# A change to a kernel

A Trainium2 kernel in raw Bass. Each change is traced through the code before it is run; then its result is given, and at the end why.

## The inputs

From the reference program:

~~~python
D_MODEL = 1024
BATCH = 1
SEQ = 256
DEPTH = 1
RWKV_HEADS = 8
RWKV_HD = 64
RWKV_W = RWKV_HEADS * RWKV_HD
DECAY_LORA = 64
ICLR_LORA = 64
VRES_LORA = 32
GATE_LORA = 128
LNX_EPS = 64e-5
SB_HEADS = 8
SB_HD = 64
SB_W = SB_HEADS * SB_HD
SB_BLOCK = 128
MEM_LEN = 256
MEM_HEADS = 4
MEM_HD = 128
MEM_W = MEM_HEADS * MEM_HD
N_BRANCH = 3
BRANCH_W = 512
D_FF = 2816
CONV_W = 3
NORM_EPS = 1e-6
RWKV_SPLITS = (RWKV_W, RWKV_W, RWKV_W, DECAY_LORA, ICLR_LORA, GATE_LORA)
RWKV_COLS = sum(RWKV_SPLITS)
IN_COLS = RWKV_COLS + 3 * SB_W + MEM_W + N_BRANCH * D_MODEL
DEPTH_2 = 2
N_A = DEPTH_2 // 2
N_B = DEPTH_2 - N_A
M_HEADS = 4
M_DQK = 128
M_DV = D_MODEL // M_HEADS
M_CHUNK = 64
M_SPLITS = [M_HEADS * M_DQK, 2 * M_HEADS * M_DQK, 2 * M_HEADS * M_DQK + M_HEADS * M_DV,
            2 * M_HEADS * M_DQK + 2 * M_HEADS * M_DV, 2 * M_HEADS * M_DQK + 2 * M_HEADS * M_DV + M_HEADS]
M_IN = 2 * M_HEADS * M_DQK + 2 * M_HEADS * M_DV + 2 * M_HEADS
A_HEADS = 8
MOBA_TOPK = 3
def setup_inputs(seed=0):
    out = dict(first_inputs(seed))
    for name, value in second_inputs(seed + 1).items():
        if name != "x":
            out[name + "_2"] = value
    return out
def setup_inputs(seed=0):
    import zlib
    import numpy as np
    out = dict(_drawn_inputs(seed))
    spreads = {}
    factors = {'decay_w2': 6.812,
     'iclr_a0': 4.123,
     'k_k': 4.18,
     'k_a': 2.86,
     'lnx_g': 3.355,
     'lnx_b': 8.0,
     'sb_q_norm_g': 6.12,
     'sb_k_norm_g': 5.764,
     'mem_norm_g': 8.0,
     'mem_q_norm_g': 8.0,
     'mem_k_norm_g': 8.0,
     'conv_b': 3.658,
     'a_h_norm_2': 5.182,
     'kv_norm_2': 8.0,
     'k_norm_2': 8.0,
     'b_norm_2': 8.0,
     'b_q_norm_2': 8.0,
     'f_conv_b_2': 6.134}
    for name, (base, spread) in spreads.items():
        noise = np.random.default_rng([zlib.crc32(name.encode()), seed]).standard_normal(out[name].shape)
        drawn = base * np.exp(spread * noise) if base else spread * noise
        out[name] = __import__('jax').numpy.asarray(drawn.astype(out[name].dtype))
    for name, factor in factors.items():
        out[name] = (out[name] * factor).astype(out[name].dtype)
    return out
~~~

## The kernel

This version passes the check below. Parts that the changes do not touch are left out, as marked.

~~~python
from contextlib import ExitStack
import concourse.bass as bass
from concourse import mybir
import numpy as np
F32 = mybir.dt.float32
F32R = mybir.dt.float32r
ALU = mybir.AluOpType
ACT = mybir.ActivationFunctionType
AX = mybir.AxisListType
P = 128
T = 256
TT = T // P
D = 1024
KD = D // P
FF = 2816
KF = FF // P
# ... lines 17 to 28 left out
for _f in range(3):
    PARAMS += [(f"cw{_f}", 3 * 2 * KF), (f"cb{_f}", 2 * KF)]
PCOL, _at = {}, 0
for _n, _k in PARAMS:
    PCOL[_n] = _at
    _at += _k
NPAR = _at
# ... lines 36 to 107 left out
SLOT_END = slot_ends()
# ... lines 109 to 133 left out
def program(nc, ins, out):
    ctx = ExitStack()
    with ctx:
        sems = {}
        def sem(name):
            if name not in sems:
                sems[name] = ctx.enter_context(nc.semaphore(name))
            return sems[name]
        psA = [ctx.enter_context(nc.psum_tensor(f"psA{i}", [P, 512], F32)) for i in range(4)]
# ... lines 143 to 155 left out
        def freed(name):
            return free(name), unit[name][1] // 4 + 1
# ... lines 158 to 160 left out
        arena = ctx.enter_context(nc.sbuf_tensor("arena", [P, int(MID * KB)], F32))
        arena2 = ctx.enter_context(nc.sbuf_tensor("arena2", [P, int((ARENA - MID) * KB)], F32))
# ... lines 163 to 168 left out
        def view(kb, c, n, off=0):
            at = int(kb * KB) + off
            half = int(MID * KB)
            assert at >= half or at + c * n <= half
            v = arena[:, at:at + c * n] if at < half else arena2[:, at - half:at - half + c * n]
            return v.rearrange("p (c n) -> p c n", c=c) if c > 1 else v
# ... lines 175 to 177 left out
        par = view(57.75, 1, NPAR)
        assert NCON1 <= 9.75 * KB and NPAR <= 2.75 * KB
        small = view(60.5, 1, 128)
        rstd = view(61, 1, T)
        wgate = view(62, KD, 8)
        HH = view(62.5, KD, T)
        HL = view(70.5, KD, T)
        base = 78.5
# ... lines 186 to 189 left out
        r0 = base + 26
# ... lines 191 to 207 left out
        z0 = r0 + 40
        z1 = z0 + 16
# ... lines 210 to 230 left out
        xT = view(z1 + 32, KD, T)
        mg = view(z1, KD, T)
        mgH = view(z1 + 8, KD, T)
        AH = view(r0, KF, T)
        AL = view(r0 + 22, KF, T)
        acc = view(z0 + 4, 2, 512)
# ... lines 237 to 242 stand in the diff
        og = view(base + 16, KD, T)
        rowLF = view(base + 24, 1, T)
        rowF = view(base + 25, 1, T)
        rowG = view(base + 26, 1, T)
        rowM2 = view(base + 27, 1, 2 * T)
        rowT = view(base + 29, 1, T)
        EM = view(base + 30, 2, T)
        ET = view(base + 32, 2, 384)
        SS = view(base + 35, 2, 384)
        dn = view(base + 38, 2, T)
        hr = view(base + 40, KD, T)
# ... lines 254 to 261 stand in the diff
        ao = view(base + 34, KD, T)
        aoH = view(base + 74, KD, T)
        con2 = view(z1 + 24, 1, NCON - NCON1)
        asq = {"q": view(base + 42, KD, T), "k": view(z1, KD, T)}
# ... lines 266 to 274 left out
        def pcol(name, i=0, rows=P):
            return par[0:rows, PCOL[name] + i:PCOL[name] + i + 1]
        ident, ones, bones = cst("ident"), cst("ones"), cst("bones")
        eps6, epsln = con1[:, CCOL["eps"][0]:CCOL["eps"][0] + 1], con1[:, CCOL["eps"][0] + 1:CCOL["eps"][0] + 2]
        omm = small[:, 0:14]
        PRE = SLOT_END["mv1"] + 3
        UPS = KF
        def fr(ap):
            first = ap.tensor.name == arena.name
            row = int(MID * KB) if first else int((ARENA - MID) * KB)
            part_, at = ap.offset // row, ap.offset % row + (0 if first else int(MID * KB))
            for (a, b), place in zip(places, rounded):
                if a * KB <= at < b * KB:
                    w = int((b - a) * KB)
                    return bass.AP(tensor=place, offset=part_ * w + at - int(a * KB),
                                   ap=[[w, ap.ap[0][1]]] + [list(x) for x in ap.ap[1:]])
            raise AssertionError(at / KB)
        def rd(ap):
            return fr(ap).bitcast(F32)
        def bc(ap, n):
# ... lines 295 to 303 stand in the diff
            for j in range(UPS % 4):
                body(UPS // 4, j)
        block = ctx.enter_context(nc.Block())
        @block.sync
        def _(sp):
            sp.dma_start(xT, ins["x"]).then_inc(sem("ld_x"), 16)
# ... lines 310 to 321 left out
            ready(sp, "x_final", 4)
            sp.dma_start(out, xT).then_inc(sem("stored"), 16)
            sp.wait_ge(sem("stored"), 16)
# ... lines 325 to 332 stand in the diff
                return ins_
            def weights(n):
                s, b = state["slot"], state["blk"]
                if b == 0:
                    pe.wait_ge(sem("w_rest"), s + 1)
                    state["inc"] = s > 0
                state["blk"] = b + n
                if state["blk"] == SLOT:
# ... lines 341 to 350 stand in the diff
            def open_(name):
                r, i = unit[name]
                assert state[r] == i, (name, i, state[r])
                state[r] += 1
                if i >= 4:
                    pe.wait_ge(free(name), i // 4)
                return bank(name)
            def close(ins_, name):
                ins_.then_inc(full(name)[0], 1)
            def project(names, src, wait=None, nk=KD):
                for n, name in enumerate(names):
                    o = open_(name)
                    for m in range(2):
                        for k in range(nk):
                            w = weights(1)
                            if wait and n == 0 and m == 0:
# ... lines 367 to 372 stand in the diff
                    w = weights(4)
                    if wait:
                        pe.wait_ge(sem(wait), k + 1)
                    for t in range(TT):
                        last = mm3(o[t][:, :], w, part(src, slice(0, P), k, slice(t * P, (t + 1) * P)),
# ... lines 378 to 386 stand in the diff
            def reduce_pairs(names, lhs, src, s, n0=0):
                for u, name in enumerate(names):
                    o = open_(name)
# ... lines 390 to 392 left out
            H, M = (HH, HL), (memH, memT)
# ... lines 394 to 587 left out
            for m in range(KD):
                for n in ORDER:
# ... lines 590 to 595 left out
                    for k in range(W4):
                        last = mm3(o[:, T:2 * T], weights(1), part((YH, ys), slice(0, P), n * W4 + k),
                                   k == 0, k == W4 - 1)
                    close(last, name)
# ... lines 600 to 606 stand in the diff
                    ai = a0 + j
                    pe.wait_ge(sem(f"freeA{ai % 4}"), i + ai // 4)
                    for m in range(2):
                        s = s0 + 2 * j + m
# ... lines 611 to 624 stand in the diff
                    o = open_(name)
                    for m in range(2):
                        for k in range(KF):
                            w = weights(1)
                            if u == 0 and m == 0:
                                ready(pe, "act_ready", f * UPS + k + 1)
                            last = mm3(o[:, m * T:(m + 1) * T], w, part((AH, AL), slice(0, P), k),
# ... lines 632 to 640 stand in the diff
            for n in range(2):
                for k in range(KD):
                    for x in H:
                        last = mm(o[0:4, n * T:(n + 1) * T], wgate[:, k, 4 * n:4 * n + 4], rd(x[:, k, :]),
# ... lines 645 to 652 left out
            for h in range(4):
# ... lines 654 to 658 left out
                if h == 0:
                    pe.wait_ge(*freed("lk1"))
# ... lines 661 to 675 left out
            for u in range(2):
# ... lines 677 to 680 left out
                        last = mm(o[:, m * T:(m + 1) * T], ones, sq2[:, 4 * u + 2 * m + e, :], e == 0, e == 1)
                close(last, f"hn{u}")
# ... lines 683 to 691 stand in the diff
            def rotate(x, src, n0):
                for u in range(4):
                    o = open_(f"b{x}r{u}")
# ... lines 695 to 729 left out
        def _(act):
            own = [0]
            def step(ins_):
                own[0] += 1
                ins_.then_inc(sem("act_step"), 1)
                act.wait_ge(sem("act_step"), own[0])
            def split_one(s, use):
                act.wait_ge(sem(f"w{s % RING}"), use * 16)
                A(fr(upper[s % HRING]), ring[s % RING], ACT.Copy).then_inc(sem("w_upper"), 1)
            def split_to(end):
                while split[0] < min(end, nslots):
                    s = split[0]
                    if s >= HRING:
                        ready(act, "slots_used", s - HRING + 1)
                    split_one(s, s // RING + 1)
                    split[0] += 1
            split, nslots = [0], ins["w"].shape[0]
            def take(name):
                if name in SLOT_END:
                    split_to(SLOT_END[name] + 2)
                act.wait_ge(*full(name))
                return bank(name)
            def upper_of(tag, src, dst, n=KD, w=1):
                for k in range(n):
                    ready(act, f"{tag}_f", k + 1)
                    A(fr(dst[:, k * w:(k + 1) * w, :]), src[:, k * w:(k + 1) * w, :], ACT.Copy)\
                        .then_inc(sem(f"{tag}_upper"), 1)
            def release(ins_, name):
                ins_.then_inc(free(name), 1)
            def A(o, i, f, **kw):
                return nc.scalar.activation(o, i, f, **kw)
            def rms(tag, name, src, sq, sd):
# ... lines 762 to 767 stand in the diff
                              scale=1.0 / n), name)
                for u, name in enumerate(names):
                    act.wait_ge(*freed(name))
                    c = dst[:, 2 * u:2 * u + 2, :]
                    A(c, c, ACT.Exp, scale=-0.5).then_inc(sem(s), 1)
            act.dma_start(memT, ins["mem"]).then_inc(sem("ld_mem"), 16)
            act.dma_start(par, ins["par"]).then_inc(sem("ld_par"), 16)
# ... lines 775 to 794 left out
            def copy2(name, dst):
                release(A(dst, take(name)[:, :], ACT.Copy), name)
# ... lines 797 to 820 left out
            A(LC, LC, ACT.Exp, scale=DECAY).then_inc(sem("decays"), 1)
            A(SG, SG, ACT.Exp, scale=-DECAY).then_inc(sem("decays"), 1)
# ... lines 823 to 833 left out
            for f in range(2):
# ... lines 835 to 839 left out
                A(eb[:, hs, :], eb[:, hs, :], ACT.Ln, bias=1.0).then_inc(sem("sb_ln"), 1)
# ... lines 841 to 843 left out
            for c in range(4):
                o = take(f"so{c}")
                A(ys[0:64, 4 + c, :], o[0:64, 0:T], ACT.Copy).then_inc(sem("act_aux"), 1)
                release(A(ys[64:128, 4 + c, :], o[64:128, T:2 * T], ACT.Copy), f"so{c}")
            def mem_exp(h):
                ready(act, "mem_max", h + 1)
                o = take(f"ms{h}")
                for t in range(TT):
                    last = A(mP[:, h % 2, t * T:(t + 1) * T], o[:, t * T:(t + 1) * T], ACT.Exp,
                             bias=small[:, 24 + 2 * h + t:25 + 2 * h + t], scale=P ** -0.5,
# ... lines 854 to 863 left out
            for t in range(TT):
                for n, name in enumerate("vbka"):
                    name = f"tr{t}.{name}"
                    release(A(tok[:, 4 * t + n, :], take(name)[:, :], ACT.Copy,
                              scale=-1.0 if n == 3 else 1.0), name)
# ... lines 869 to 877 left out
            A(fr(YH[:, 4:12, :]), ys[:, 4:12, :], ACT.Copy).then_inc(sem("ys_upper"), 1)
            for c in range(4):
                o = take(f"y{c}")
                A(YT[0:64, c, :], o[0:64, 0:T], ACT.Copy).then_inc(sem("act_aux"), 1)
                release(A(YT[64:128, c, :], o[64:128, T:2 * T], ACT.Copy), f"y{c}")
            for u in range(2):
                release(A(YQ[:, 2 * u:2 * u + 2, :], take(f"var{u}")[:, :], ACT.Sqrt, bias=epsln,
                          scale=1.0 / 64), f"var{u}")
            ready(act, "ys")
            A(fr(YH[:, 0:4, :]), ys[:, 0:4, :], ACT.Copy).then_inc(sem("ys_upper"), 1)
            act.dma_start(xT, ins["x"]).then_inc(sem("ld_x2"), 16)
            def merged_upper(m):
                ready(act, "merged", m + 1)
                A(fr(mgH[:, m, :]), mg[:, m, :], ACT.Copy).then_inc(sem("merged_upper"), 1)
            for i in range(KD * 3):
                name = f"br{i // 3}.{ORDER[i % 3]}"
                if i >= 2:
                    act.wait_ge(*freed(f"br{(i - 2) // 3}.{ORDER[(i - 2) % 3]}"))
                A(sgm[:, i % 2, :], take(name)[:, 0:T], ACT.Sigmoid).then_inc(sem("gate"), 1)
# ... lines 897 to 920 stand in the diff
                        A(acc[:, j % 2, m * T:(m + 1) * T], psA[ai % 4][:, m * T:(m + 1) * T], ACT.Identity,
                          scale=par[:, bass.ds(cc, 1)], bias=par[:, bass.ds(cb, 1)])\
                            .then_inc(sem("tap2"), 1)
                    for s in (s0 + 2 * j + 4, s0 + 2 * j + 5):
                        ready(act, "slots_used", i * 8 + (s - HRING + 1))
# ... lines 926 to 945 stand in the diff
            ready(act, "f_row")
            step(A(rowT[0:4, :], rowLF[0:4, :], ACT.Abs))
            step(A(rowT[0:4, :], rowT[0:4, :], ACT.Exp, scale=-1.0))
            A(rowT[0:4, :], rowT[0:4, :], ACT.Ln, bias=1.0).then_inc(sem("f_ln"), 1)
# ... lines 950 to 953 left out
            A(small[:, 96:97], small[:, 88:89], ACT.Copy).then_inc(free("gcol"), 1)
            for h in range(4):
                ready(act, "e_in", h + 1)
                step(A(ET[:, h % 2, 0:T], ET[:, h % 2, 0:T], ACT.Exp, scale=-1.0, bias=small[:, 88 + h:89 + h]))
                A(ET[:, h % 2, T:T + P], ET[:, h % 2, T:T + P], ACT.Exp, scale=-1.0,
                  bias=small[:, 92 + h:93 + h]).then_inc(sem("e_out"), 1)
                if h >= 2:
                    ready(act, "l_den", h - 1)
                release(A(EM[:, h % 2, :], take(f"mb{h}")[:, T:2 * T], ACT.Exp, scale=-1.0), f"mb{h}")
                A(dn[:, h % 2, :], take(f"dn{h}")[:, 0:T], ACT.Abs).then_inc(free(f"dn{h}"), 1)
            for u in range(2):
# ... lines 965 to 980 stand in the diff
            copies(["bv00", "bv01"], [av[:, t, 0:512] for t in range(TT)])
            inverse_root([f"bkn{u}" for u in range(4)], asq["k"], P, "a_inv")
            copies(["bv10", "bv11"], [av[:, t, 512:1024] for t in range(TT)])
            split_to(SLOT_END["bv11"] + 3)
            def a_exp(h):
# ... lines 986 to 988 left out
                for t in range(TT):
                    s = slice(t * P, 3 * P if t else P)
                    last = A(aP[:, h % 3, s], aS[:, h % 3, s], ACT.Exp,
                             bias=small[:, 56 + 2 * h + t:57 + 2 * h + t], scale=P ** -0.5,
# ... lines 993 to 996 left out
            for h in range(8):
                if h < 6:
                    a_exp(h + 2)
                release(A(aPT[:, h % 2, :], take(f"at{h}")[:, 0:384], ACT.Copy), f"at{h}")
# ... lines 1001 to 1007 stand in the diff
        def _(pool):
            def mul(o, a, b):
                return nc.gpsimd.tensor_tensor(o, a, b, ALU.mult)
            def rest_of(tag, x, upper_, done, n=KD, w=1):
                for k in range(n):
                    ready(pool, f"{tag}_upper", k + 1)
                    c = slice(k * w, (k + 1) * w)
                    nc.gpsimd.tensor_tensor(fr(x[:, c, :]), x[:, c, :], rd(upper_[:, c, :]), ALU.subtract)\
                        .then_inc(sem(done), 1)
# ... lines 1017 to 1019 left out
            for u in range(2):
                s = slice(2 * u, 2 * u + 2)
                mul(BN[:, s, :], K1[:, s, :], K1[:, s, :]).then_inc(sem("kk_sq"), 1)
            ready(pool, "cum", 4)
            pool.wait_ge(*freed("dl1"))
            nc.gpsimd.tensor_tensor(SG, LC, SG, ALU.subtract).then_inc(sem("cum_prev"), 1)
            for n, (src, dst, names, s) in enumerate(((sbqk, sqs, ("sq0", "sq1", "sk0", "sk1"), "sb_sq"),
                                                      (mqk, sqm, ("mq0", "mq1", "mk0", "mk1"), "mem_sq"))):
                pool.wait_ge(*freed("mv1"))
                for u, name in enumerate(names):
                    pool.wait_ge(*freed(name))
                    c = slice(2 * u, 2 * u + 2)
                    mul(dst[:, c, :], src[:, c, :], src[:, c, :]).then_inc(sem(s), 1)
            ready(pool, "fm", 3)
            nc.gpsimd.memset(SG, 0.0).then_inc(sem("zeros"), 1)
            nc.gpsimd.memset(view(r0 + 28, 1, 512), 0.0).then_inc(sem("zeros"), 1)
            for g in range(4):
                pool.wait_ge(*freed(f"qd{4 * g + 3}"))
                v = quad[:, 4 * g:4 * g + 4, 0:P]
                nc.gpsimd.tensor_tensor(v, v, bc(ident, 4), ALU.add).then_inc(sem("LT"), 1)
            for u in range(2):
# ... lines 1041 to 1047 stand in the diff
                    n0 = u * 2 + f * UPS * 2
                    hi, hr_, lr_ = [x[:, bass.ds(u, 1), :].rearrange("p a n -> p (a n)")
                                    for x in (rd(AH), fr(AH), fr(AL))]
                    ready(pool, "silu", u + (f * UPS + 1))
                    mul(gv[:, j % 2, :], sil[:, j % 2, :], acc[:, j % 2, T:2 * T])\
                        .then_inc(sem("act_part"), 1)
                    ready(pool, "act_part", n0 + 1)
                    nc.gpsimd.tensor_copy(hr_, gv[:, j % 2, :]).then_inc(sem("act_part"), 1)
# ... lines 1056 to 1071 stand in the diff
                    pool.wait_ge(*freed(f"b{x}{u}"))
                    s = slice(2 * u, 2 * u + 2)
                    mul(asq[x][:, s, :], src[:, s, :], src[:, s, :]).then_inc(sem("a_sq"), 1)
                for u in range(4):
                    ready(pool, "a_n", n0 + u + 1)
# ... lines 1077 to 1083 stand in the diff
            def mark(ins_):
                own[0] += 1
                ins_.then_inc(sem("dve_step"), 1)
            def settle():
                dve.wait_ge(sem("dve_step"), own[0])
            def step(ins_):
                mark(ins_)
                settle()
# ... lines 1092 to 1095 left out
            def split_to(end):
                while split[0] < min(end, nslots):
                    split_one(split[0], split[0] + 1)
                    split[0] += 1
# ... lines 1100 to 1102 left out
            def take(name):
                if name in SLOT_END:
                    split_to(SLOT_END[name] + 2)
                dve.wait_ge(*full(name))
                return bank(name)
            def release(ins_, name):
                ins_.then_inc(free(name), 1)
            V = nc.vector
            def tt(o, a, b, op):
                return V.tensor_tensor(o, a, b, op)
            def stt(o, a, s, b, op0, op1):
                return V.scalar_tensor_tensor(out=o, in0=a, scalar=s, in1=b, op0=op0, op1=op1)
# ... lines 1115 to 1121 stand in the diff
            V.tensor_scalar(omm, par[:, PCOL["mu"]:PCOL["mu"] + 14], -1.0, 1.0, ALU.mult, ALU.add)\
                .then_inc(sem("omm"), 1)
            dve.wait_ge(sem("ld_x"), 16)
# ... lines 1125 to 1163 left out
            tt(AR[:, 4:8, :], r_, GG, ALU.mult).then_inc(sem("fm"), 1)
            pump()
            settle()
            tt(K1, K1, LC, ALU.mult).then_inc(sem("fm"), 1)
# ... lines 1168 to 1177 left out
            tt(LC, KM, LC, ALU.mult).then_inc(sem("fm"), 1)
            V.memset(small[:, 120:121], 0.0).then_inc(sem("bonus_in"), 1)
            V.memset(small[:, 121:122], 0.0).then_inc(sem("bonus_in"), 1)
# ... lines 1181 to 1197 left out
            for f in range(2):
# ... lines 1199 to 1201 left out
                stt(eb[:, hs, :], zb[:, hs, :], 0.0, eb[:, hs, :], ALU.max, ALU.add).then_inc(sem("sb_sp"), 1)
# ... lines 1203 to 1249 left out
            tt(fr(ys[:, 4:12, :]), ys[:, 4:12, :], rd(YH[:, 4:12, :]), ALU.subtract).then_inc(sem("ys_split"), 1)
            ready(dve, "zeros", 2)
            for q in range(4):
# ... lines 1253 to 1259 left out
                if q < 3:
                    o = take(f"st{q}").rearrange("p (c n) -> p c n", c=4)
                    for r in (0, 64):
# ... lines 1263 to 1265 left out
                        src = o[rs, :, rs]
                        if q:
                            step(tt(d, src, ST[q][rs, :, rs], ALU.add))
                            src = d
# ... lines 1270 to 1273 left out
                    if q:
                        V.memset(small[:, 122:123], 0.0).then_inc(free(f"st{q}"), 1)
                    else:
                        dve.wait_ge(*freed("st0"))
                    V.memset(small[:, 123:124], 0.0).then_inc(sem("state"), 1)
# ... lines 1279 to 1291 left out
            tt(ys[:, 0:4, :], YT, GT, ALU.mult).then_inc(sem("ys"), 1)
            ready(dve, "ys_upper", 2)
            tt(fr(ys[:, 0:4, :]), ys[:, 0:4, :], rd(YH[:, 0:4, :]), ALU.subtract).then_inc(sem("ys_split"), 1)
            def merged_rest(m):
                ready(dve, "merged_upper", m + 1)
                tt(fr(mg[:, m, :]), mg[:, m, :], rd(mgH[:, m, :]), ALU.subtract).then_inc(sem("merged_rest"), 1)
            for m in range(KD):
                for n in range(3):
# ... lines 1300 to 1311 left out
                    if n == 1:
                        step(tt(mg[:, m, :], mg[:, m, :], prod, ALU.add))
                    else:
# ... lines 1315 to 1356 stand in the diff
            settle()
            release(V.tensor_scalar(rowLF[0:4, :], o[0:4, T:2 * T], pcol("bf", 0, 4), None, ALU.add), "gt")
            dve.wait_ge(*freed("gt"))
            V.memset(small[:, 119:120], 0.0).then_inc(sem("f_row"), 1)
# ... lines 1361 to 1363 left out
            tt(rowG[0:4, :], rowG[0:4, :], rowF[0:4, :], ALU.subtract).then_inc(sem("g_row"), 1)
            ready(dve, "g_row")
            step(V.tensor_tensor_scan(rowM2[0:4, 0:T], cst("one", 4), rowG[0:4, :], 0.0, ALU.mult, ALU.max))
            tt(rowM2[0:4, T:2 * T], rowM2[0:4, 0:T], rowF[0:4, :], ALU.add).then_inc(sem("m_row"), 1)
            split_to(SLOT_END["lo3"] + 3)
            for h in range(4):
# ... lines 1370 to 1374 left out
                tt(ET[:, h % 2, T:T + P], o[:, P:T], cst("posI")[:, 0:P], ALU.add).then_inc(sem("e_in"), 1)
# ... lines 1376 to 1381 left out
                V.reciprocal(d, d).then_inc(sem("l_den"), 1)
                ready(dve, "l_den", h + 1)
                o = take(f"nm{h}")
                for e in range(2):
                    tt(hr[:, 2 * h + e, :], o[:, e * T:(e + 1) * T], d, ALU.mult).then_inc(sem("l_hr"), 1)
                ready(dve, "l_hr", 2 * h + 2)
                V.memset(small[:, 118:119], 0.0).then_inc(free(f"nm{h}"), 1)
# ... lines 1389 to 1395 left out
            settle()
            for c in range(KD):
                if c % 2 == 0:
                    dve.wait_ge(*freed(f"lo{c // 2}"))
# ... lines 1400 to 1411 stand in the diff
                    name = f"b{x}r{u}"
                    release(tt(asq[x][:, c, :], take(name).rearrange("p (c n) -> p c n", c=2),
                               bc(cst("sin"), 2), ALU.mult), name)
                    dve.wait_ge(*freed(name))
                    ready(dve, "a_cos", n0 + u + 1)
                    tt(dst[:, c, :], asq[x][:, c, :], atm[x][:, c, :], ALU.add).then_inc(sem("a_rope"), 1)
# ... lines 1418 to 1440 left out
            for h in range(8):
# ... lines 1442 to 1444 left out
                rs = small[:, 72 + 2 * h:74 + 2 * h]
                step(V.reciprocal(rs, rs))
                p_ = aP[:, h % 3, :]
# ... lines 1448 to 1455 stand in the diff
def token_blocks(w):
    k, n = w.shape
    return w.reshape(k // P, P, n // 512, 4, P).transpose(2, 0, 3, 1, 4).reshape(-1, P, P)
# ... lines 1459 to 1464 left out
def kernel(**inputs):
# ... lines 1466 to 1470 left out
    rw, sq, sk, sv, mq, gates = [w_in[:, cut[i]:cut[i + 1]] for i in range(6)]
# ... lines 1472 to 1474 left out
    aw = a["a_w_in_2"][0]
    def ffn(up, down, swap):
        return [feature_blocks(pairs(up, swap)), feature_blocks(down)]
# ... lines 1478 to 1488 left out
    par = np.zeros((P, NPAR), np.float32)
# ... lines 1490 to 1503 left out
    for f, (cw, cb, swap) in enumerate(((a["conv_w"][0], a["conv_b"][0], False),
                                        (a["f_conv_w_2"][0], a["f_conv_b_2"][0], True),
                                        (a["f_conv_w_2"][1], a["f_conv_b_2"][1], True))):
# ... lines 1507 to 1522 left out
~~~

## The check

Each version is built for the chip and then run in the instruction-level simulator with its race detector on. The run must end, and the outputs must be finite and agree with the reference within bounds. A version can fail by a data race, a semaphore race, a deadlock, NaN or inf, wrong values, a read of memory that it has not written, or a refusal by the build. The simulator fills memory that was never written with NaN and refuses most reads of bytes that still belong to an earlier tile. The race detector takes semaphore waits and drains, with what follows from them, as order. Queue order serves between TensorE's matmuls and transposes, except in the row-tile case below; on another engine it does not order a compute instruction's write after an earlier compute instruction's read, whatever the distance. It also counts as data races, when nothing orders them, two engines on one PSUM bank and 32-partition quadrant, reads included; two matmuls from different row tiles of one tiling mode into one bank and quadrant; and two Pool instructions in which different Q7 cores both read or both write the same 16 partitions, the cores being counted from each operand's start partition. A wait on an engine's compute instruction covers its earlier compute instructions. Most reads of SBUF or PSUM bytes last written under another tensor's name are refused, padding included.

## Change 1, to the kernel above

~~~diff
--- before.py
+++ after.py
@@ -237,6 +237,11 @@
         sil = view(z0 + 8, 2, T)
         gv = view(z0 + 10, 2, T)
         sq8 = view(z1, KD, T)
+        ub = view(z0 + 12, 2, 512)
+        GX = {"f0": (view(r0 + 6, KD, T), view(r0 + 14, KD, T)), "b": (view(base, KD, T), view(z1 + 8, KD, T))}
+        for _t in ("l", "f1", "f2"):
+            GX[_t] = (view(z1 + 8, KD, T), view(z1 + 16, KD, T))
+        GQ = {"f0": view(r0 + 28, KD, T), "l": sq8, "f1": sq8, "b": sq8, "f2": sq8}
         assert z1 + 40 <= ARENA
         lqk = view(base, 8, T)
         lv = view(base + 8, TT, D)
@@ -254,8 +259,6 @@
         sq2 = view(base + 48, KD, T)
         hsd = view(base + 56, 4, T)
         hrH = view(base + 60, KD, T)
-        h2H = view(base, KD, T)
-        h2L = view(z1 + 8, KD, T)
         ak = view(base + 8, KD, T)
         aq = view(base + 16, KD, T)
         av = view(base + 26, TT, D)
@@ -295,9 +298,11 @@
             return ap.unsqueeze(1).to_broadcast([ap.shape[0], n, ap.shape[1]])
         def ready(eng, name, n=1):
             eng.wait_ge(sem(name), n)
-        def up_loop(eng, body):
+        def up_loop(eng, body, first, between=None):
             for j in range(4):
-                body(0, j)
+                first(j)
+            if between:
+                between()
             with eng.Fori(1, UPS // 4) as i:
                 for j in range(4):
                     body(i, j)
@@ -325,8 +330,8 @@
         @block.tensor
         def _(pe):
             state = {"slot": 0, "blk": 0, "A": 0, "B": 0, "inc": False}
-            def mm(o, l, r, start, stop):
-                ins_ = nc.tensor.matmul(o, l, r, start=start, stop=stop)
+            def mm(o, l, r, start, stop, shared=False):
+                ins_ = nc.tensor.matmul(o, l, r, start=start, stop=stop, skip_group_check=shared)
                 if state["inc"]:
                     ins_.then_inc(sem("slots_used"), 1)
                     state["inc"] = False
@@ -341,10 +346,10 @@
                     state["slot"], state["blk"] = s + 1, 0
                 c = slice(b * P, (b + n) * P)
                 return fr(upper[s % HRING][:, c]), fr(ring[s % RING][:, c])
-            def mm3(o, w, x, start, stop, turn=False):
+            def mm3(o, w, x, start, stop, turn=False, shared=False):
                 for n, (a, b) in enumerate(((0, 0), (1, 0), (0, 1))):
                     l, m = (x[b], w[a]) if turn else (w[a], x[b])
-                    last = mm(o, l, m, start and n == 0, stop and n == 2)
+                    last = mm(o, l, m, start and n == 0, stop and n == 2, shared)
                 return last
             def part(x, *at):
                 return fr(x[0][at]), fr(x[1][at])
@@ -367,6 +372,28 @@
                                 pe.wait_ge(sem(wait), k + 1)
                             last = mm3(o[:, m * T:(m + 1) * T], w, part(src, slice(0, P), k), k == 0, k == nk - 1)
                     close(last, name)
+            def project_first(name, src, wait):
+                o = open_(name)
+                assert state["blk"] == 0
+                w = [[], []]
+                for m in range(2):
+                    w[m] = [weights(1) for k in range(KD)]
+                    if m:
+                        state["inc"] = False
+                    for k in range(6):
+                        if m == 0:
+                            ready(pe, wait, k + 1)
+                        mm3(o[:, m * T:(m + 1) * T], w[m][k], part(src, slice(0, P), k), k == 0 and m == 0, False,
+                            shared=True)
+                for m in range(2):
+                    for k in range(6, KD):
+                        if m == 0:
+                            ready(pe, wait, k + 1)
+                        elif k == 6:
+                            state["inc"] = True
+                        last = mm3(o[:, m * T:(m + 1) * T], w[m][k], part(src, slice(0, P), k), False, k == KD - 1,
+                                   shared=True)
+                close(last, name)
             def project_tok(names, src, wait=None):
                 o = [open_(n) for n in names]
                 for k in range(KD):
@@ -378,9 +405,9 @@
                                    k == 0, k == KD - 1, turn=True)
                         if k == KD - 1:
                             close(last, names[t])
-            def sum_squares(name, tag, sq):
+            def sum_squares(name, tag, sq, n=1):
                 o = open_(name)
-                ready(pe, f"sq_{tag}")
+                ready(pe, f"sq_{tag}", n)
                 for k in range(KD):
                     last = mm(o[:, 0:T], ones, sq[:, k, :], k == 0, k == KD - 1)
                 close(last, name)
@@ -600,7 +627,6 @@
             ready(pe, "merged_rest", KD)
             project([f"wo{u}" for u in range(4)], (mgH, mg))
             def ffn(f, rms):
-                sum_squares(rms, f"f{f}", sq8)
                 a0, s0 = unit[f"up{f}.0"][1], state["slot"]
                 assert state["blk"] == 0 and state["A"] == a0
                 def up(i, j):
@@ -611,14 +637,18 @@
                         pe.wait_ge(sem("w_rest"), i * 8 + (s + 1))
                         state["inc"] = True
                         for k in range(KD):
-                            if isinstance(i, int) and i == 0 and j == 0 and m == 0:
-                                ready(pe, f"h_f{f}", k + 1)
                             c = slice(k * P, (k + 1) * P)
                             last = mm3(psA[ai % 4][:, m * T:(m + 1) * T],
                                        (fr(upper[s % HRING][:, c]), fr(ring[s % RING][:, c])),
                                        part(H, slice(0, P), k), k == 0, k == KD - 1)
                     last.then_inc(sem(f"fullA{ai % 4}"), 1)
-                up_loop(pe, up)
+                def first(j):
+                    if j == 0:
+                        project_first(f"up{f}.0", GX[f"f{f}"], f"xg_f{f}")
+                        sum_squares(rms, f"f{f}", GQ[f"f{f}"], 4)
+                    else:
+                        project([f"up{f}.{j}"], GX[f"f{f}"])
+                up_loop(pe, up, first, lambda: ready(pe, f"h_f{f}", KD))
                 state["slot"], state["A"] = s0 + 2 * UPS, a0 + UPS
                 for u in range(KD // 2):
                     name = f"down{f}.{u}"
@@ -632,9 +662,10 @@
                                        k == 0, k == KF - 1)
                     close(last, name)
             ffn(0, "r2")
-            sum_squares("r3", "l", sq8)
-            project(["lq0", "lq1", "lk0", "lk1"], H, "h_l")
-            project_tok(["lv00", "lv01"], H)
+            project_first("lq0", GX["l"], "xg_l")
+            sum_squares("r3", "l", GQ["l"], 4)
+            project(["lq1", "lk0", "lk1"], GX["l"])
+            project_tok(["lv00", "lv01"], H, "h_l")
             project_tok(["lv10", "lv11"], H)
             o = open_("gt")
             pe.wait_ge(sem("ld_wg"), 16)
@@ -683,9 +714,9 @@
             ready(pe, "hr_rest", 4)
             project([f"aw{u}" for u in range(4)], (hrH, hr))
             ffn(1, "r4")
-            sum_squares("r5", "a", sq8)
-            H2 = (h2H, h2L)
-            project([f"bq{u}" for u in range(4)], H2, "h_b")
+            project_first("bq0", GX["b"], "xg_b")
+            sum_squares("r5", "b", GQ["b"], 4)
+            project([f"bq{u}" for u in range(1, 4)], GX["b"])
             project(["bk0", "bk1"], H, "h_a")
             reduce_pairs([f"bqn{u}" for u in range(4)], ones, asq["q"], "a_sq")
             project(["bk2", "bk3"], H)
@@ -762,6 +793,15 @@
                 A(sq, src, ACT.Square).then_inc(sem(f"sq_{tag}"), 1)
                 o = take(name)
                 release(A(sd, o[:, 0:T], ACT.Sqrt, bias=eps6, scale=1.0 / D), name)
+            def gained(tag, g, units, x):
+                for u, name in enumerate(units):
+                    split_to(SLOT_END[name] + 2)
+                    ready(act, x, u + 1)
+                    for k in (2 * u, 2 * u + 1):
+                        A(fr(GX[tag][0][:, k, :]), xT[:, k, :], ACT.Copy, scale=pcol(g, k))\
+                            .then_inc(sem(f"xg_{tag}_upper"), 1)
+            def root(name, sd):
+                release(A(sd, take(name)[:, 0:T], ACT.Sqrt, bias=eps6, scale=1.0 / D), name)
             def inverse_root(names, dst, n, s):
                 for u, name in enumerate(names):
                     release(A(dst[:, 2 * u:2 * u + 2, :], take(name)[:, :], ACT.Ln, bias=eps6,
@@ -897,24 +937,36 @@
                 if i % 3 == 0 and i:
                     merged_upper(i // 3 - 1)
             merged_upper(KD - 1)
-            def ffn(f, rms_, xready):
-                for u in range(4):
-                    split_to(SLOT_END[xready[0] + str(u)] + 2)
-                ready(act, xready[1], 4)
+            def ffn(f, rms_, g, xready):
                 if f == 0:
                     act.dma_start(con2, ins["con"][:, NCON1:NCON]).then_inc(sem("ld_con2"), 16)
-                rms(f"f{f}", rms_, xT, sq8, rstd)
-                upper_of(f"h_f{f}", HL, HH)
+                gained(f"f{f}", g, [xready[0] + str(u) for u in range(4)], xready[1])
                 s0 = SLOT_END[f"up{f}.0"] - 2
                 assert split[0] == s0 + 2
                 split_to(s0 + 4)
                 a0 = unit[f"up{f}.0"][1]
+                def first(j):
+                    split_to(s0 + 2 * j + 6)
+                    if j == 0:
+                        root(rms_, rstd)
+                    ready(act, "scaled", 4 * f + j + 1)
+                    for m in range(2):
+                        A(acc[:, j % 2, m * T:(m + 1) * T], ub[:, j % 2, m * T:(m + 1) * T], ACT.Identity,
+                          scale=pcol(f"cw{f}", 4 * KF + 2 * j + m), bias=pcol(f"cb{f}", 2 * j + m))\
+                            .then_inc(sem("tap2"), 1)
+                    if j < 2:
+                        for k in range(4 * j, 4 * j + 4):
+                            ready(act, f"h_f{f}_f", k + 1)
+                            A(fr(HH[:, k, :]), HL[:, k, :], ACT.Copy).then_inc(sem(f"h_f{f}_upper"), 1)
+                    ready(act, "conv", j + (f * UPS + 1))
+                    if j >= 2:
+                        ready(act, "act_ready", j + (f * UPS - 1))
+                    A(sil[:, j % 2, :], acc[:, j % 2, 0:T], ACT.Silu).then_inc(sem("silu"), 1)
                 def up(i, j):
                     ai = a0 + j
                     u = i * 4 + j
                     act.wait_ge(sem(f"fullA{ai % 4}"), i + ai // 4 + 1)
-                    if not (isinstance(i, int) and i == 0 and j < 2):
-                        ready(act, "act_ready", u + (f * UPS - 1))
+                    ready(act, "act_ready", u + (f * UPS - 1))
                     for m in range(2):
                         cc = u * 2 + (PCOL[f"cw{f}"] + 4 * KF + m)
                         cb = u * 2 + (PCOL[f"cb{f}"] + m)
@@ -926,20 +978,13 @@
                         split_one(s, i + (s // RING + 1))
                     ready(act, "conv", u + (f * UPS + 1))
                     A(sil[:, j % 2, :], acc[:, j % 2, 0:T], ACT.Silu).then_inc(sem("silu"), 1)
-                up_loop(act, up)
+                up_loop(act, up, first)
                 split[0] = s0 + 2 * UPS + 4
-            def after_down(f, x):
-                for u in range(4):
-                    split_to(SLOT_END[f"down{f}.{u}"] + 2)
-                ready(act, x, 4)
-            ffn(0, "r2", ("wo", "x1"))
-            after_down(0, "x2")
-            rms("l", "r3", xT, sq8, rstd)
+            ffn(0, "r2", "n2", ("wo", "x1"))
+            gained("l", "an", [f"down0.{u}" for u in range(4)], "x2")
+            split_to(SLOT_END["lq0"] + 2)
+            root("r3", rstd)
             upper_of("h_l", HL, HH)
-            for n, name in enumerate(("lq0", "lq1")):
-                release(A(lqk[:, 2 * n:2 * n + 2, :], take(name)[:, :], ACT.Copy, scale=P ** -0.5), name)
-            copy2("lk0", lqk[:, 4:6, :])
-            copy2("lk1", lqk[:, 6:8, :])
             for a in range(2):
                 for t in range(TT):
                     copy2(f"lv{a}{t}", lv[:, t, a * 512:(a + 1) * 512])
@@ -965,16 +1010,15 @@
                 release(A(hsd[:, 2 * u:2 * u + 2, :], take(f"hn{u}")[:, :], ACT.Sqrt, bias=eps6,
                           scale=1.0 / T), f"hn{u}")
             upper_of("hr", hr, hrH, 4, 2)
-            ffn(1, "r4", ("aw", "x3"))
-            after_down(1, "x4")
-            rms("a", "r5", xT, sq8, rstd)
-            upper_of("h_b", h2L, h2H)
+            ffn(1, "r4", "f0", ("aw", "x3"))
+            gained("b", "bn", [f"down1.{u}" for u in range(4)], "x4")
+            split_to(SLOT_END["bq0"] + 2)
+            root("r5", rstd)
             upper_of("h_a", HL, HH)
             def copies(names, dst):
                 for n, d in zip(names, dst):
                     copy2(n, d)
             pair = [slice(2 * u, 2 * u + 2) for u in range(4)]
-            copies([f"bq{u}" for u in range(4)], [aq[:, c, :] for c in pair])
             copies(["bk0", "bk1"], [ak[:, c, :] for c in pair[:2]])
             inverse_root([f"bqn{u}" for u in range(4)], asq["q"], P, "a_inv")
             copies(["bk2", "bk3"], [ak[:, c, :] for c in pair[2:]])
@@ -1001,7 +1045,7 @@
                 release(A(ao[:, h, :], take(f"ao{h}")[:, 0:T], ACT.Copy), f"ao{h}")
                 act.wait_ge(*freed(f"ao{h}"))
                 A(fr(aoH[:, h, :]), ao[:, h, :], ACT.Copy).then_inc(sem("ao_upper"), 1)
-            ffn(2, "r6", ("bo", "x5"))
+            ffn(2, "r6", "f1", ("bo", "x5"))
             for u in range(4):
                 split_to(SLOT_END[f"down2.{u}"] + 2)
         @block.gpsimd
@@ -1041,7 +1085,13 @@
                 s = slice(2 * u, 2 * u + 2)
                 pool.wait_ge(*freed(f"mean{u}"))
                 mul(YQ[:, s, :], YT[:, s, :], YT[:, s, :]).then_inc(sem("y_sq"), 1)
-            def ffn(f):
+            def squares(tag, x):
+                for u in range(4):
+                    ready(pool, x, u + 1)
+                    c = slice(2 * u, 2 * u + 2)
+                    mul(GQ[tag][:, c, :], xT[:, c, :], xT[:, c, :]).then_inc(sem(f"sq_{tag}"), 1)
+            def ffn(f, x):
+                squares(f"f{f}", x)
                 rest_of(f"h_f{f}", HL, HH, f"h_f{f}")
                 def up(i, j):
                     u = i * 4 + j
@@ -1056,16 +1106,17 @@
                     ready(pool, "act_part", n0 + 2)
                     nc.gpsimd.tensor_tensor(lr_, gv[:, j % 2, :], hi, ALU.subtract)\
                         .then_inc(sem("act_ready"), 1)
-                up_loop(pool, up)
-            ffn(0)
+                up_loop(pool, up, lambda j: up(0, j))
+            ffn(0, "x1")
+            squares("l", "x2")
             rest_of("h_l", HL, HH, "h_l")
             for u in range(2):
                 ready(pool, "l_hr", 4 * u + 4)
                 s = slice(4 * u, 4 * u + 4)
                 mul(sq2[:, s, :], hr[:, s, :], hr[:, s, :]).then_inc(sem("l_sq"), 1)
             rest_of("hr", hr, hrH, "hr_rest", 4, 2)
-            ffn(1)
-            rest_of("h_b", h2L, h2H, "h_b")
+            ffn(1, "x3")
+            squares("b", "x4")
             rest_of("h_a", HL, HH, "h_a")
             for x, src, n0 in (("q", aq, 0), ("k", ak, 4)):
                 for u in range(4):
@@ -1077,7 +1128,7 @@
                     s = slice(2 * u, 2 * u + 2)
                     mul(atm[x][:, s, :], src[:, s, :], bc(cst("cos"), 2)).then_inc(sem("a_cos"), 1)
             rest_of("ao", ao, aoH, "ao_rest")
-            ffn(2)
+            ffn(2, "x5")
         @block.vector
         def _(dve):
             own = [0]
@@ -1115,7 +1166,9 @@
             def norm(tag, name, src, dst, g, sd):
                 dve.wait_ge(*freed(name))
                 step(V.reciprocal(sd, sd))
-                for k in range(KD):
+                gains(tag, src, dst, g, sd, range(KD))
+            def gains(tag, src, dst, g, sd, ks):
+                for k in ks:
                     stt(dst[:, k, :], src[:, k, :], pcol(g, k), sd, ALU.mult, ALU.mult)\
                         .then_inc(sem(f"h_{tag}_f"), 1)
             dve.wait_ge(sem("ld_par"), 16)
@@ -1315,42 +1368,68 @@
                         tt(mg[:, m, :], mg[:, m, :], prod, ALU.add).then_inc(sem("merged"), 1)
                         ready(dve, "merged", m + 1)
             merged_rest(KD - 1)
-            def residual(names, s):
+            def residual(names, s, tag=None, g=None):
                 for u, name in enumerate(names):
                     c = slice(2 * u, 2 * u + 2)
                     step(tt(xT[:, c, :], xT[:, c, :], take(name).rearrange("p (c n) -> p c n", c=2), ALU.add))
                     V.memset(small[:, 124:125], 0.0).then_inc(free(name), 1)
                     V.memset(small[:, 125:126], 0.0).then_inc(sem(s), 1)
-            def ffn(f, rms_, g, s):
-                norm(f"f{f}", rms_, xT, HL, g, rstd)
+                    if tag:
+                        for k in (2 * u, 2 * u + 1):
+                            ready(dve, f"xg_{tag}_upper", k + 1)
+                            stt(fr(GX[tag][1][:, k, :]), xT[:, k, :], pcol(g, k), rd(GX[tag][0][:, k, :]),
+                                ALU.mult, ALU.subtract).then_inc(sem(f"xg_{tag}"), 1)
+            def taps(f, u, j, src):
+                for back in (1, 2):
+                    for m in range(2):
+                        cc = u * 2 + (PCOL[f"cw{f}"] + (2 - back) * 2 * KF + m)
+                        d = acc[:, j % 2, m * T + back:(m + 1) * T]
+                        stt(d, src[:, m * T:(m + 1) * T - back], par[:, bass.ds(cc, 1)], d, ALU.mult, ALU.add)\
+                            .then_inc(sem("taps"), 1)
+                    dve.wait_ge(sem("taps"), u * 4 + (f * UPS * 4 + 2 * back))
+            def ffn(f, rms_, g, s, tag, g2):
                 a0, s0 = unit[f"up{f}.0"][1], SLOT_END[f"up{f}.0"] - 2
                 assert split[0] == s0 + 2
                 split_to(s0 + 4)
+                def first(j):
+                    split_to(s0 + 2 * j + 6)
+                    if j == 0:
+                        dve.wait_ge(*freed(rms_))
+                        step(V.reciprocal(rstd, rstd))
+                    ai = a0 + j
+                    dve.wait_ge(sem(f"fullA{ai % 4}"), ai // 4 + 1)
+                    mark(tt(ub[:, j % 2, :].rearrange("p (m n) -> p m n", m=2),
+                            psA[ai % 4].rearrange("p (m n) -> p m n", m=2), bc(rstd, 2), ALU.mult))
+                    settle()
+                    V.memset(small[:, 126:127], 0.0).then_inc(sem(f"freeA{ai % 4}"), 1)
+                    V.memset(small[:, 117:118], 0.0).then_inc(sem("scaled"), 1)
+                    if j < 2:
+                        gains(f"f{f}", xT, HL, g, rstd, range(4 * j, 4 * j + 4))
+                    ready(dve, "tap2", j * 2 + (f * UPS * 2 + 2))
+                    taps(f, j, j, ub[:, j % 2, :])
+                    V.memset(small[:, 127:128], 0.0).then_inc(sem("conv"), 1)
                 def up(i, j):
                     ai = a0 + j
                     u = i * 4 + j
                     dve.wait_ge(sem(f"fullA{ai % 4}"), i + ai // 4 + 1)
                     ready(dve, "tap2", u * 2 + (f * UPS * 2 + 2))
-                    for back in (1, 2):
-                        for m in range(2):
-                            cc = u * 2 + (PCOL[f"cw{f}"] + (2 - back) * 2 * KF + m)
-                            d = acc[:, j % 2, m * T + back:(m + 1) * T]
-                            last = stt(d, psA[ai % 4][:, m * T:(m + 1) * T - back], par[:, bass.ds(cc, 1)], d,
-                                       ALU.mult, ALU.add)
-                            last.then_inc(sem(f"taps"), 1)
-                        dve.wait_ge(sem("taps"), u * 4 + (f * UPS * 4 + 2 * back))
+                    taps(f, u, j, psA[ai % 4])
                     V.memset(small[:, 126:127], 0.0).then_inc(sem(f"freeA{ai % 4}"), 1)
                     V.memset(small[:, 127:128], 0.0).then_inc(sem("conv"), 1)
                     for s in (s0 + 2 * j + 4, s0 + 2 * j + 5):
                         split_one(s, i * 8 + (s + 1))
-                up_loop(dve, up)
+                up_loop(dve, up, first)
                 split[0] = s0 + 2 * UPS + 4
-                residual([f"down{f}.{u}" for u in range(4)], s)
+                residual([f"down{f}.{u}" for u in range(4)], s, tag, g2)
             dve.wait_ge(sem("ld_x2"), 16)
-            residual([f"wo{u}" for u in range(4)], "x1")
-            ffn(0, "r2", "n2", "x2")
+            residual([f"wo{u}" for u in range(4)], "x1", "f0", "n2")
+            ffn(0, "r2", "n2", "x2", "l", "an")
             dve.wait_ge(sem("ld_con2"), 16)
+            split_to(SLOT_END["lq0"] + 2)
             norm("l", "r3", xT, HL, "an", rstd)
+            for n, name in enumerate(("lq0", "lq1", "lk0", "lk1")):
+                release(stt(lqk[:, 2 * n:2 * n + 2, :], take(name).rearrange("p (c n) -> p c n", c=2),
+                            P ** -0.5 if n < 2 else 1.0, bc(rstd, 2), ALU.mult, ALU.mult), name)
             split_to(SLOT_END["lv11"] + 2)
             o = take("gt")
             mark(V.tensor_scalar(rowG[0:4, :], o[0:4, 0:T], pcol("bi", 0, 4), None, ALU.add))
@@ -1400,12 +1479,13 @@
                 if c % 2:
                     c2 = slice(c - 1, c + 1)
                     tt(hr[:, c2, :], hr[:, c2, :], og[:, c2, :], ALU.mult).then_inc(sem("hr_f"), 1)
-            residual([f"aw{u}" for u in range(4)], "x3")
-            ffn(1, "r4", "f0", "x4")
-            norm("b", "r5", xT, h2L, "bn", rstd)
-            for k in range(KD):
-                stt(HL[:, k, :], xT[:, k, :], pcol("kvn", k), rstd, ALU.mult, ALU.mult)\
-                    .then_inc(sem("h_a_f"), 1)
+            residual([f"aw{u}" for u in range(4)], "x3", "f1", "f0")
+            ffn(1, "r4", "f0", "x4", "b", "bn")
+            split_to(SLOT_END["bq0"] + 2)
+            norm("a", "r5", xT, HL, "kvn", rstd)
+            for u in range(4):
+                release(tt(aq[:, 2 * u:2 * u + 2, :], take(f"bq{u}").rearrange("p (c n) -> p c n", c=2),
+                           bc(rstd, 2), ALU.mult), f"bq{u}")
             def rope(x, dst, n0, spare, end):
                 for u in range(4):
                     c = slice(2 * u, 2 * u + 2)
@@ -1448,8 +1528,8 @@
                 step(V.tensor_scalar(p_[:, 0:P], p_[:, 0:P], rs[:, 0:1], None, ALU.mult))
                 V.tensor_scalar(p_[:, P:3 * P], p_[:, P:3 * P], rs[:, 1:2], None, ALU.mult)\
                     .then_inc(sem("a_p"), 1)
-            residual([f"bo{u}" for u in range(4)], "x5")
-            ffn(2, "r6", "f1", "x_final")
+            residual([f"bo{u}" for u in range(4)], "x5", "f2", "f1")
+            ffn(2, "r6", "f1", "x_final", None, None)
 def feature_blocks(w):
     k, n = w.shape
     return w.reshape(k // P, P, n // P, P).transpose(2, 0, 1, 3).reshape(-1, P, P)
~~~

### Trace

1. The hunks, in order.
- Views: `ub` at z0+12 (2 x 512), `GX` pairs per tag, `GQ` square buffers. `h2H`, `h2L` go.
- `up_loop` gains `first` and `between`.
- `mm`/`mm3` gain `shared`, passed as `skip_group_check`.
- New `project_first`: one bank, two weight slots, `slots_used`, `xg_*`.
- `sum_squares` waits for n counts of `sq_*`.
- PE `ffn`, the `l` stage and the `b` stage: projections run on un-normalised `GX`, the square sum comes after the first one.
- ACT: `gained`, `root`, a new `first(j)` in `ffn`. The `lq`/`lk`/`bq` copies go.
- Pool: `squares` on xT. `up_loop` runs `up(0, j)` as its first.
- DVE: `gains`, `residual` with tag, `taps`, `first(j)` with `ub`, `scaled`, `small[:,117]`, and scaled copies to `lqk` and `aq`.

2. Space. base = 78.5, r0 = 104.5, z0 = 144.5, z1 = 160.5. AH covers r0..r0+22, AL r0+22..r0+44 = z0+4, acc z0+4..8, sil z0+8..10, gv z0+10..12, ub z0+12..16 = z1. These are disjoint. GX["f0"] is r0+6..r0+22, which is AH rows 6 to 21. GQ["f0"] is r0+28..36, AL rows 6 to 13. Does Pool reach AH[6] before PE has finished with GX? Pool's u=6 needs `silu`, which needs the bank of up 6, and PE fills that after all four `first` units. Matmuls complete in program order, so this closes. GX l/f1/f2 at z1+8..24 stops at con2 (z1+24).

3. Is z1+16..24 in `places`, so that `fr` finds it? The list is left out; this cannot be decided here. The written names agree: ACT writes `fr(GX[tag][0])`, DVE reads `rd(...)` and writes `fr(GX[tag][1])`, PE reads by `part`.

4. Unit order. `project_first("lq0", ...)` now opens before `sum_squares("r3", ...)`, and `open_` asserts `state[r] == i`. If both units sat in one ring the assertion would fail. The ring assignment is left out. For r2 the old `assert state["A"] == a0` does not settle the ring either. It stays open and is not counted as a fault.

5. `project_first` in PSUM. Only k=0, m=0 has start. The Trainium skill's PSUM page states that this clears the written-bits of the whole bank in the quadrants written, so m=1's first matmul finds clear bits in columns T..2T and overwrites. Later k add. The two halves use disjoint columns, so the interleaving is sound.

6. `slots_used` in `project_first`. The first block of slot s sets inc, and the first matmul of m=0 carries it. Loading m=1's weights sets inc again, and `state["inc"] = False` drops it while slot s still serves k=6,7. At m=1, k=6 it is set to True, after m=0's last matmul. Two increments, neither early. Closed.

7. Deadlock in the residual loop. DVE does `x1` += 1, then waits `xg_f0_upper` 2u+1, 2u+2. ACT waits x1 at u+1 after splitting the next unit's slots. Those slots need only PE progress, and DVE split the same ones in `take`. No cycle appears.

8. Splits in `first`, taking HRING as 4 for illustration. j=0: slots s0+4, s0+5 need `slots_used` s0+2, the start of up 1. PE gets there after xg 8 and sq 4, neither of which waits on ACT's `first`. j=3: slots to s0+11 need s0+8, the start of up 4. That needs `h_f` at 8, supplied by ACT's uppers at j=0,1 and Pool's rests. The loop then splits from i*8+s0+4 = s0+12 at i=1, and ends at i=5, j=1 with s0+47, count s0+48, matching `s0 + 2 * UPS + 4`. No cycle.

9. DVE `first(j)`. The product of bank and rstd goes to `ub[:, j % 2, :]`; one input is in PSUM, which is legal. `settle()` precedes the memsets that increment `freeA` and `scaled`. `ub` slot 0 is rewritten at j=2: ACT's reads of it at j=0 were covered by DVE's `tap2` wait at 2, and DVE's own by the `taps` wait. Closed.

10. `acc` is also a ring of two. Who reads slot 0 for u=0? ACT: `A(sil[:, j % 2, :], acc[:, j % 2, 0:T], ACT.Silu)`. Pool: `mul(gv[:, j % 2, :], sil[:, j % 2, :], acc[:, j % 2, T:2 * T])`. Who rewrites it? ACT at j=2, with `A(acc[:, j % 2, m * T:(m + 1) * T], ub[...], ACT.Identity, ...)`.

11. The old ACT body put `ready(act, "act_ready", u + (f * UPS - 1))` ahead of the acc writes from j=2 on: at u=2, f=0 it waited for 1, which says Pool had finished u=0. The new `first` has `if j >= 2: ready(act, "act_ready", j + (f * UPS - 1))`, but below the acc writes, the upper copies and the `conv` wait. It guards sil only.

12. Does another wait order the j=2 acc write after Pool's u=0 read?
- Before it, ACT passes `split_to(s0 + 10)`, which rests on `slots_used` and weight DMAs. PE increments `slots_used` in `project`, which waits for weights and A banks. The banks of up 0 to 3 were freed by earlier units, not by Pool's u=0.
- It passes `ready(act, "scaled", 4 * f + 3)`. DVE raises that after the bank of up 2, with no wait on `act_ready` or `act_part`.
- - ACT's earlier waits for j=1, besides those of `split_to` and on `scaled`, are `tap2`-fed `conv` and `h_f0_f`, both DVE.
- PE's `h_f` wait comes after all four firsts and would cover Pool's rests only.
So no wait covers it.

13. Can the overlap really occur? Pool does eight `rest_of` operations, some on rows that ACT copies at j=1, before `up(0, 0)` reads acc. ACT can be at j=2 by then. Pool may read the third unit's values, and the accesses are unordered on any schedule. The silu of j=0 reading acc[:, 0, 0:T] and the j=2 write of those columns are also two ACT instructions with no semaphore between; a write after an earlier read on one engine is not ordered by the queue. j=3 repeats this on slot 1 with u=1.

14. Loop trips after that. up(1,0), u=4: `act_ready` at 3 precedes its acc writes, so u=2 is covered. The last trip, u=21, waits for 20. Only j=2 and j=3 lack cover, in each of the three ffn calls.

15. Remaining places. `freed("lk1")` on PE now covers the four DVE writes of lqk. Pool's waits on `freed("bq{u}")` cover the aq writes. GX["b"] uses base..base+8 and z1+8..16, as the removed `h2H`/`h2L` did. rstd is rewritten by ACT only after the next square sum, which follows the readers through PE.

16. Weighing. The unseen `places` and ring lines might refuse the build, but nothing printed shows it. The acc overwrite in ffn 0 at j=2 lacks an order on every schedule. The forecast is a data race between ACT's acc write and the reads of unit 0 by Pool and ACT.

Verdict before the run: it fails with a data race (chance of passing: 4 in 100).

### Result

The version failed with a data race.

~~~text
RaceCondition: Single-core race (core 0)
WRITE(arena2) without proper synchronization with prior op READ(arena2) which is Pool instruction #53, but this WRITE is only synchronized with Pool instructions through #44.
Prior Instruction I-10552 :  PL TensorTensor wait:S[silu]>=1 out=[dt.float32@arena2_set+12800:[[24704, 128], [1, 256]]] in=[dt.float32@arena2_set+12288:[[24704, 128], [1, 256]], dt.float32@arena2_set+11520:[[24704, 128], [1, 256]]] op=AluOpType.mult  update:S[act_part]++1
Current Instruction I-8968 : ACT Activation out=[dt.float32@arena2_set+11520:[[24704, 128], [1, 256]]] in=[dt.float32@arena2_set+13568:[[24704, 128], [1, 256]], dt.float32@arena_set+15043:[[26752, 128], [1, 1]], dt.float32@arena_set+14999:[[26752, 128], [1, 1]], 0] func=ActivationFunctionType.Identity  update:S[tap2]++1
~~~

## Trying a fix

Steps 11 to 13 found this: Pool #53, I-10552, is unit 0's `mul` reading `acc[:, 0, T:2 * T]` (+11520). ACT's I-8968 is the j=2 `Identity` write there, covered only through Pool #44. Unit 0's `act_ready` must come before that write, and unit 1's before j=3.

~~~diff
--- before.py
+++ after.py
@@ -951,4 +951,6 @@
                         root(rms_, rstd)
                     ready(act, "scaled", 4 * f + j + 1)
+                    if j >= 2:
+                        ready(act, "act_ready", j + (f * UPS - 1))
                     for m in range(2):
                         A(acc[:, j % 2, m * T:(m + 1) * T], ub[:, j % 2, m * T:(m + 1) * T], ACT.Identity,
@@ -960,6 +962,4 @@
                             A(fr(HH[:, k, :]), HL[:, k, :], ACT.Copy).then_inc(sem(f"h_f{f}_upper"), 1)
                     ready(act, "conv", j + (f * UPS + 1))
-                    if j >= 2:
-                        ready(act, "act_ready", j + (f * UPS - 1))
                     A(sil[:, j % 2, :], acc[:, j % 2, 0:T], ACT.Silu).then_inc(sem("silu"), 1)
                 def up(i, j):
~~~

At j=2 and j=3 the moved wait covers Pool's `acc` read and, through `silu`, ACT's own. It cannot deadlock: all eight upper copies and the first two silus precede it, so Pool can finish units 0 and 1. Counts stay unchanged, and `sil` remains guarded. A later stage may still hide a race in the reused `GX` or `GQ` space, or a wrong value, since the run stopped in the first ffn. That leaves a moderate risk. Chance of passing: 77 in 100.

The patched version passed the check.

The run confirms that the order at the moved wait satisfies the check in all three ffn calls; the patched version was not run on a chip. The patch cures the fault. ACT gives up the overlap of its `acc` writes at j = 2 and j = 3 with Pool's units 0 and 1. Both hunks ran together, so neither is proven alone, and the code shows no further place to mend.

## Why change 1 failed

The deciding rule is the check's: semaphore waits make order between engines. Before the change the ACT body waited `act_ready` ahead of its `acc` writes, and that wait protected Pool's read of the slot. The Trainium skill's architecture page calls unsynchronised access by parallel engines a real hazard, so a chip could multiply unit 2's values into unit 0; that is not run.

The trace in hindsight. The forecast of a data race was right, and steps 11 and 12 decided it.

Step 13 is false in "also two ACT instructions with no semaphore between": ACT's Silu of j = 0 precedes its j = 1 `tap2` increments, DVE waits `tap2` at 4 before `conv`, and ACT waits `conv` at 2 before j = 2, so that pair is ordered. Step 16 repeats it in "reads of unit 0 by Pool and ACT"; only Pool's read is unordered. ACT's own read therefore did not need the moved wait.

Steps 3 and 4 rested on left-out lines; the version was built and run, so neither refused it. Step 8 assumed HRING as 4. Step 14's j = 3 gap also closes in the patched version, which waits `act_ready` at 2 for f = 0 before writing.

To carry over. When the first trips of a pipelined loop are rewritten as a separate body, check that every rewrite of a reused buffer slot is still ordered after the last reads of that slot, by the old wait or by another that covers them, and follow chains through other engines before calling a same-engine pair unordered.
